# A change to a kernel

A Trainium2 kernel in raw Bass. Each change is traced through the code before it is run; then its result is given, and at the end why.

## The inputs

From the reference program:

~~~python
D_MODEL = 2048
BATCH = 1
SEQ = 512
DEPTH = 1
CHUNK = 64
CONV_WIDTH = D_MODEL
CONV_K = 3
SSM_WIDTH = D_MODEL // 2
SSM_GROUP = 16
SSM_GROUPS = SSM_WIDTH // SSM_GROUP
SSM_STATE = 64
DT_MIN = 0.001
DT_MAX = 0.1
RMS_EPS = 1e-6
_SIZES = (CONV_WIDTH, CONV_WIDTH, CONV_WIDTH, CONV_WIDTH,
          SSM_WIDTH, SSM_WIDTH,
          D_MODEL, D_MODEL)
N_IN = int(sum(_SIZES))
SPLITS = tuple(int(s) for s in np.cumsum(_SIZES)[:-1])
D_MIX = D_MODEL
WIDTH_A = D_MIX // 2
WIDTH_B = D_MIX - WIDTH_A
CHUNK_2 = 128
HEADS_A = 8
DH_A = WIDTH_A // HEADS_A
HEADS_B = 16
DH_B = WIDTH_B // HEADS_B
Q_BLOCK = 128
EPS = 1e-6
SPLIT_SIZES = (WIDTH_A, WIDTH_A, WIDTH_A, WIDTH_B, WIDTH_B, WIDTH_B, WIDTH_B, HEADS_B)
D_IN = sum(SPLIT_SIZES)
_drawn_inputs = setup_inputs
def setup_inputs(seed=0):
    out = dict(first_inputs(seed))
    for name, value in second_inputs(seed + 1).items():
        if name != "x":
            out[name + "_2"] = value
    return out
def setup_inputs(seed=0):
    import zlib
    import numpy as np
    out = dict(_drawn_inputs(seed))
    spreads = {}
    factors = {'norm_g': 5.152,
     'a_re': 64.0,
     'a_im': 64.0,
     'log_dt': 64.0,
     'b_re': 64.0,
     'b_im': 64.0,
     'c_re': 64.0,
     'c_im': 64.0,
     'b_glu': 200.0,
     'b_ada_2': 4.881,
     'ln_v_b_2': 8.0,
     'd_skip': 3.435,
     'w_glu': 4.84,
     'w_out_b': 2.993}
    for name, (base, spread) in spreads.items():
        noise = np.random.default_rng([zlib.crc32(name.encode()), seed]).standard_normal(out[name].shape)
        drawn = base * np.exp(spread * noise) if base else spread * noise
        out[name] = __import__('jax').numpy.asarray(drawn.astype(out[name].dtype))
    for name, factor in factors.items():
        out[name] = (out[name] * factor).astype(out[name].dtype)
    return out
~~~

## The kernel

This version passes the check below. Parts that the changes do not touch are left out, as marked.

~~~python
from collections import deque
import numpy as np
import concourse.bass as bass
from concourse import mybir
F32 = mybir.dt.float32
F32R = mybir.dt.float32r
I32 = mybir.dt.int32
ALU = mybir.AluOpType
ACT = mybir.ActivationFunctionType
AX = mybir.AxisListType.X
S = 512
EPS = 1e-6
KB = 1024
BASE = 16512
MAGIC = 12582912.0
NW = 3
NB = 3
AHEAD = 2
PARAMS = [
    "xT", "w1", "wg", "wa", "wb", "wo", "w2", "wvv", "wf", "w3", "ada", "cols", "are", "aim", "ldt",
    "bstk", "cre", "cim", "wsT", "bsb",
]
COLS = [("g1", 16), ("fg", 16), ("g2", 16), ("fg2", 16), ("cw", 48), ("bglu", 8), ("dsk", 8),
        ("bada", 48), ("c2", 16), ("lng", 8), ("lnb", 8), ("bf", 1)]
class Flow:
    def __init__(self, engines, sems):
        self.engines = engines
        self.sems = sems
        self.count = {e: 0 for e in sems}
        self.seen = {e: {} for e in engines}
# ... lines 31 to 43 left out
    def op(self, eng, fn, *after):
        self._wait(eng, after)
        fn(self.engines[eng]).then_inc(self.sems[eng], 1)
        self.count[eng] += 1
        return self.sems[eng], self.count[eng]
    def quiet(self, eng, fn, *after):
        self._wait(eng, after)
        fn(self.engines[eng])
    def dma(self, slot, fn, *after):
        self._wait("sp", after)
        fn(self.engines["sp"]).then_inc(slot[0], 16)
        slot[1] += 16
        return slot[0], slot[1]
def stream_order(t):
    out = []
    def tiles(tag, w, m):
        for c in range(w.shape[1]):
            out.append((tag, w[m, c]))
# ... lines 62 to 71 left out
    for c in range(16):
        for part in (0, 2, 1, 3):
            for kc in range(2):
                out.append(("a", t["w1"][16 * part + c, kc]))
                if n % 20 < 16 and n < 120:
                    out.append(("ada", t["ada"][n // 20, n % 20]))
                n += 1
    for m in range(16):
# ... lines 80 to 102 left out
def program(nc, t, out):
    sem_names = ["pe", "act", "dve", "pool"]
    fl = Flow({"pe": nc.tensor, "act": nc.scalar, "dve": nc.vector, "pool": nc.gpsimd, "sp": nc.sync},
              {e: nc.alloc_semaphore("s_" + e) for e in sem_names})
    op, quiet = fl.op, fl.quiet
    def slot(name):
        return [nc.alloc_semaphore("d_" + name), 0]
    def at(name, kb, shape, dt=F32):
        return nc.alloc_sbuf_tensor_at(name, shape, dt, offset=BASE + int(kb * KB))
    bank = [nc.alloc_psum_tensor(f"bank{i}", [128, 512], F32) for i in range(8)]
    free = [[] for _ in range(8)]
    scratch = {n: nc.dram_tensor("scr_" + n, [k, 128, 512], F32, kind="Internal").ap()
               for n, k in (("zb", 8), ("ga", 16), ("gb", 16), ("x1", 16))}
    hH, hL = at("hH", 0, [128, 16, 512], F32R), at("hL", 32, [128, 16, 512], F32R)
    MA = at("MA", 0, [128, 16, 512])
    ybH, ybL = at("ybH", 32, [128, 8, 512], F32R), at("ybL", 48, [128, 8, 512], F32R)
    mL = at("mL", 32, [128, 16, 512], F32R)
    X1 = at("X1", 0, [128, 16, 512])
    QA = at("QA", 0, [65, 2, 2, 512])
    KA = at("KA", 8, [65, 2, 2, 512])
    PR = at("PR", 16, [128, 4, 512])
    PT = at("PT", 24, [128, 4, 512])
    WS = at("WS", 0, [128, 8, 128])
    BSB = at("BSB", 4, [128, 8, 128])
    CON = at("CON", 8, [128, 8, 128])
    SQ = at("SQ", 12, [128, 1024])
    MX = at("MX", 16, [128, 2, 512])
    YF = at("YF", 32, [128, 16, 512])
    X2 = at("X2", 0, [128, 16, 512])
    AH, AL = at("AH", 64, [128, 16, 512], F32R), at("AL", 96, [128, 16, 512], F32R)
    XS = at("XS", 96, [128, 16, 512])
    XG = at("XG", 80, [128, 8, 512])
    BH, BL = at("BH", 64, [128, 8, 512], F32R), at("BL", 80, [128, 8, 512], F32R)
    mH = at("mH", 96, [128, 16, 512], F32R)
    h2H, h2L = at("h2H", 64, [128, 16, 512], F32R), at("h2L", 96, [128, 16, 512], F32R)
    yH, yL = at("yH", 64, [128, 16, 512], F32R), at("yL", 96, [128, 16, 512], F32R)
    CB = at("CB", 64, [128, 2, 32, 32])
    CR = at("CR", 72, [128, 2, 32, 16])
    SM = at("SM", 76, [128, 32, 32])
    E0 = at("E0", 80, [128, 2, 32, 32])
    W0 = at("W0", 88, [128, 2, 32, 16])
    BRAW = at("BRAW", 92, [96, 2, 2, 128])
    BSTK = at("BSTK", 94, [96, 2, 2, 128], F32R)
    URAW = at("URAW", 96, [96, 2, 512])
    USTK = at("USTK", 100, [96, 2, 512], F32R)
    TAB = at("TAB", 104, [128, 2, 2, 512])
    V = at("V", 112, [128, 4, 512])
    HH = at("HH", 120, [128, 2, 2, 512])
    YK = at("YK", 64, [128, 16, 512])
    W = at("W", 128, [128, NW, 1024])
    WH, WL = at("WH", 140, [128, NB, 1024], F32R), at("WL", 152, [128, NB, 1024], F32R)
    U = at("U", 164, [128, 8, 512])
    VV = at("VV", 164, [128, 4, 1024])
    SO = at("SO", 180, [128, 2, 512])
    SI = at("SI", 184, [128, 2, 512])
    T = at("T", 188, [128, 4, 512])
    CV = at("CV", 196, [128, 514])
    ACC = at("ACC", 198.25, [128, 1024])
    RS = at("RS", 198.25, [128, 2, 512])
    ncol = sum(n for _, n in COLS)
    PC = at("PC", 202.25, [128, ncol])
    ONE = at("ONE", 203.25, [128, 128])
    IDT = at("IDT", 203.75, [128, 128])
    CAU = at("CAU", 204.25, [128, 128])
    MOD = at("MOD", 204.75, [128, 48])
    SC = at("SC", 205, [128, 16])
    ST = at("ST", 205.25, [128, 80])
    NF = at("NF", 205.75, [16, 512])
    col, k = {}, 0
    for name, n in COLS:
        col[name] = PC[:, k:k + n]
        k += n
    order = stream_order(t)
    wsl = [slot(f"w{i}") for i in range(NW)]
    landed, wfree, parts, used = {}, {}, {}, {}
    state = {"next": 0, "split": 0, "use": 0, "cur": [], "lag": 0}
    ada = {"n": 0, "acc": None, "free": None}
    def fetch(i):
        if i < len(order):
            src = order[i][1]
            landed[i] = fl.dma(wsl[i % NW], lambda e, i=i, src=src: e.dma_start(W[:, i % NW, :], src),
                               wfree.get(i - NW))
    low_on = {"every": 0}
    def ada_chunk(i):
        n = ada["n"]
        cb, kt = n // 16, n % 16
        w, c = W[:, i % NW, :], SC[:, kt:kt + 1]
        if kt == 0:
            m = op("dve", lambda e: e.tensor_scalar(ACC[:, :], w, c, None, ALU.mult),
                   landed[i], ada["free"], ada["c"])
        else:
            m = op("dve", lambda e: e.scalar_tensor_tensor(out=ACC[:, :], in0=w, scalar=c, in1=ACC[:, :],
                                                           op0=ALU.mult, op1=ALU.add),
                   landed[i], ada["acc"])
        ada["acc"] = m
        wfree[i] = m
        ada["n"] += 1
        if kt == 15:
            def reduce(cb=cb, m=m):
                for q in range(8):
                    mm = op("pe", lambda e: e.matmul(bank[3][:, q:q + 1], ACC[:, q * 128:(q + 1) * 128],
                                                     ONE[:, 0:1], start=True, stop=True), m, free[3])
                k0 = cb * 8
                free[3] = [op("dve", lambda e: e.tensor_tensor(MOD[:, k0:k0 + 8], bank[3][:, 0:8],
                                                               col["bada"][:, k0:k0 + 8], ALU.add), mm)]
                ada["free"] = free[3]
                ada["mod"] = free[3]
            ada["due"] = (state["use"] + 3, reduce)
    def prepare():
        i = state["next"]
        if i >= len(order):
            return False
        state["next"] += 1
        if order[i][0] == "ada":
            ada_chunk(i)
        else:
            n = state["split"]
            state["split"] += 1
            b = n % NB
            w, wh, wl = W[:, i % NW, :], WH[:, b, :], WL[:, b, :]
            mh = op("act", lambda e: e.activation(wh, w, ACT.Copy), landed[i], used.get(n - NB))
            who = "pool" if low_on["every"] and n % low_on["every"] == 0 else "dve"
            ml = op(who, lambda e: e.tensor_tensor(wl, w, wh.bitcast(F32), ALU.subtract),
                    mh, landed[i], used.get(n - NB))
            wfree[i] = [mh, ml]
            parts[n] = (b, [mh, ml])
        fetch(i + NW)
        return True
    def chunk():
        n = state["use"]
        state["use"] += 1
        if "due" in ada and ada["due"][0] <= n:
            ada.pop("due")[1]()
        while state["split"] <= n + AHEAD and prepare():
            pass
        return n, parts[n][0], parts[n][1]
    beside = deque()
    debt = [0.0]
    def pump(budget):
        debt[0] += budget
        while beside and debt[0] > 0:
            try:
                cost = next(beside[0])
                debt[0] -= cost
            except StopIteration:
                beside.popleft()
        if not beside:
            debt[0] = 0.0
    def drain_beside():
        while beside:
            pump(1.0)
    BUDGET = {"v": 0.0}
    def products8(b, kc, nch, XH, XL, ready):
        n, s, m = chunk()
        for k8 in range(8):
            k = 8 * kc + k8
            wh, wl = WH[:, s, 128 * k8:128 * k8 + 128], WL[:, s, 128 * k8:128 * k8 + 128]
            first, last = k == 0, k == 8 * nch - 1
            quiet("pe", lambda e: e.matmul(bank[b][:, :], wh, XH[:, k, :], start=first, stop=False),
                  m, ready[k], free[b] if first else None)
            quiet("pe", lambda e: e.matmul(bank[b][:, :], wh, XL[:, k, :], start=False, stop=False))
            def low(e):
                return e.matmul(bank[b][:, :], wl, XH[:, k, :], start=False, stop=last)
            if k8 == 7:
                mark = op("pe", low)
            else:
                quiet("pe", low)
        used[n] = mark
        return mark
    def project(b, nch, XH, XL, ready):
        for kc in range(nch):
            mark = products8(b, kc, nch, XH, XL, ready)
            if kc < nch - 1:
                pump(BUDGET["v"])
        return mark
    ring = {"n": 1}
    def next_bank():
        ring["n"] += 1
        return ring["n"] % 3
    def split(H, L, src, after, war=None):
        mh = op("act", lambda e: e.activation(H, src, ACT.Copy), after, war)
        ml = op("dve", lambda e: e.tensor_tensor(L, src, H.bitcast(F32), ALU.subtract), mh, after, war)
        return [mh, ml]
    d_par = slot("par")
    pc = fl.dma(d_par, lambda e: e.dma_start(PC[:, :], t["cols"]))
    one = op("pool", lambda e: e.memset(ONE[:, :], 1.0))
    z1 = op("pool", lambda e: e.memset(IDT[:, :], 0.0))
    z2 = op("pool", lambda e: e.memset(CAU[:, :], 0.0))
    idt = op("pool", lambda e: e.affine_select(out=IDT[:, :], in_=IDT[:, :], compare_op=ALU.not_equal,
                                               fill=1.0, base=0, pattern=[[-1, 128]],
                                               channel_multiplier=1), z1)
    cau = op("pool", lambda e: e.affine_select(out=CAU[:, :], in_=CAU[:, :], compare_op=ALU.is_ge,
                                               fill=-1e30, base=0, pattern=[[-1, 128]],
                                               channel_multiplier=1), z2)
    dx = [slot(f"x{i}") for i in range(8)]
    fetch(0)
    xin = [fl.dma(dx[i], lambda e, i=i: e.dma_start(XS[:, 2 * i:2 * i + 2, :],
                                                    t["xT"][2 * i:2 * i + 2].rearrange("k p s -> p k s")))
           for i in range(8)]
    for i in range(1, NW):
        fetch(i)
    d_ssm = [slot(f"ssm{i}") for i in range(3)]
    def token_sums(x, b, *after):
        for q in range(4):
            mm = op("pe", lambda e: e.matmul(bank[b][:, q:q + 1], x[:, 128 * q:128 * q + 128], ONE[:, 0:1],
                                             start=True, stop=True), free[b], one, *after)
        return mm
    def inv_rms(i, b, mm, pre=None, times=None):
        r, v, y = R4(i), R4(4), R4(5)
        m = op("dve", lambda e: e.tensor_scalar(v, bank[b][:, 0:4], 1.0 / 2048, EPS if pre is None else 0.0,
                                                ALU.mult, ALU.add), mm)
        free[b] = [m]
        if pre is not None:
            m = op("dve", lambda e: e.tensor_tensor(v, v, pre, ALU.mult), m)
            m = op("dve", lambda e: e.tensor_tensor(v, v, pre, ALU.mult), m)
            m = op("dve", lambda e: e.tensor_scalar(v, v, EPS, None, ALU.add), m)
        m = op("act", lambda e: e.activation(y, v, ACT.Sqrt), m)
        m = op("dve", lambda e: e.reciprocal(r, y), m)
        m = op("dve", lambda e: e.tensor_tensor(y, r, r, ALU.mult), m)
        m = op("dve", lambda e: e.tensor_tensor(y, y, v, ALU.mult), m)
        m = op("dve", lambda e: e.tensor_scalar(y, y, -0.5, 1.5, ALU.mult, ALU.add), m)
        m = op("dve", lambda e: e.tensor_tensor(r, r, y, ALU.mult), m)
        if times is not None:
            m = op("dve", lambda e: e.tensor_tensor(r, r, times, ALU.mult), m)
        return m
    def spread(i, b, *after):
        for q in range(4):
            mm = op("pe", lambda e: e.matmul(bank[b][:, 128 * q:128 * q + 128],
                                             R4(i)[:, q:q + 1].to_broadcast([128, 128]), IDT[:, :],
                                             start=True, stop=True), free[b], idt, *after)
        return mm
    def R4(i):
        return ST[:, 56 + 4 * i:60 + 4 * i]
    prepare()
    acc = None
    tfree = [None, None]
    xg = {}
    for k in range(16):
        tk = T[:, k % 2, :]
        sq = op("act", lambda e, tk=tk, k=k: e.activation(tk, XS[:, k, :], ACT.Square), xin[k // 2], tfree[k % 2])
        if k == 0:
            acc = op("dve", lambda e, tk=tk: e.tensor_copy(SO[:, 0, :], tk), sq)
        else:
            acc = op("dve", lambda e, tk=tk: e.tensor_tensor(SO[:, 0, :], SO[:, 0, :], tk, ALU.add), sq, acc)
        tfree[k % 2] = acc
        if k % 2:
            xg[k] = op("pool", lambda e: e.tensor_scalar(XG[:, k // 2, :], XS[:, k, :], col["g1"][:, k:k + 1],
                                                         None, ALU.mult), xin[k // 2], pc)
    for i in range(2):
        prepare()
    rs = inv_rms(0, 0, token_sums(SO[:, 0, :], 0, acc))
    rs = spread(0, 3, rs)
    rs_sb = op("act", lambda e: e.activation(RS[:, 0, :], bank[3][:, :], ACT.Copy), rs)
    hready = []
    for k in range(16):
        x = XS[:, k, :] if k % 2 == 0 else XG[:, k // 2, :]
        if k % 2 == 0:
            m = op("dve", lambda e: e.scalar_tensor_tensor(out=x, in0=x, scalar=col["g1"][:, k:k + 1],
                                                           in1=RS[:, 0, :], op0=ALU.mult, op1=ALU.mult), rs_sb, pc)
        else:
            m = op("pool", lambda e: e.tensor_tensor(x, x, RS[:, 0, :], ALU.mult), rs_sb, xg[k])
        hready.append(split(hH[:, k, :], hL[:, k, :], x, m))
    free[3] = [rs_sb]
    xs_free = hready[-1]
    ada["free"] = hready[-1]
    ada["c"] = op("act", lambda e: e.activation(SC[:, :], col["c2"], ACT.Silu), pc)
    dve_last = [None]
    def dv(fn, *after):
        dve_last[0] = op("dve", fn, dve_last[0], *after)
        return dve_last[0]
    def ts(o, a, s1, s2, o0, o1=None, *after):
        if o1 is None:
            return dv(lambda e: e.tensor_scalar(o, a, s1, None, o0), *after)
        return dv(lambda e: e.tensor_scalar(o, a, s1, s2, o0, o1), *after)
    def tt(o, a, b, o0, *after):
        return dv(lambda e: e.tensor_tensor(o, a, b, o0), *after)
    def stt(o, a, s, b, o0, o1, *after):
        return dv(lambda e: e.scalar_tensor_tensor(out=o, in0=a, scalar=s, in1=b, op0=o0, op1=o1), *after)
    def exp_steps(dst, x, n, r, sc, *after):
        ts(dst, x, -87.3, 88.7, ALU.max, ALU.min, *after)
        ts(n, dst, 1.4426950408889634, MAGIC, ALU.mult, ALU.add)
        ts(n, n, -MAGIC, None, ALU.add)
        stt(r, n, -0.693359375, dst, ALU.mult, ALU.add)
        stt(r, n, 2.12194440e-4, r, ALU.mult, ALU.add)
        yield 0.5
        ts(dst, r, 1.0 / 5040, None, ALU.mult)
        for c in (1.0 / 720, 1.0 / 120, 1.0 / 24, 1.0 / 6, 0.5, 1.0):
            stt(dst, dst, c, r, ALU.add, ALU.mult)
        yield 0.7
        ts(dst, dst, 1.0, None, ALU.add)
        ts(sc, n, 127.0, 8388608.0, ALU.add, ALU.mult)
        tt(dst, dst, sc.bitcast(F32), ALU.mult)
        stt(dst, x, -87.3, dst, ALU.is_gt, ALU.mult)
        yield 0.5
    def sm(i):
        return SM[:, i, :]
    SMI = at("SMI", 76 + 3.75, [128, 32], I32)
    ssm = {}
    def ssm_params():
        da = fl.dma(d_ssm[0], lambda e: e.dma_start(sm(0), t["are"]))
        db = fl.dma(d_ssm[1], lambda e: e.dma_start(sm(1), t["aim"]))
        dc = fl.dma(d_ssm[2], lambda e: e.dma_start(sm(2), t["ldt"]))
        d_c = slot("cr")
        fl.dma(d_c, lambda e: e.dma_start(CR[:, 0], t["cre"]))
        dcr = fl.dma(d_c, lambda e: e.dma_start(CR[:, 1], t["cim"]))
        cz = op("pool", lambda e: e.memset(CB[:, :, :, :], 0.0))
        yield 0.1
        are, aim, ldt, dt, zr, zi, n, r, mag = (sm(i) for i in range(9))
# ... lines 411 to 414 left out
        m, y, q, y2, sn, cs, aq, sq_, t0 = (sm(i) for i in range(9, 18))
        ts(m, zi, 0.6366197723675814, MAGIC, ALU.mult, ALU.add)
        ts(m, m, -MAGIC, None, ALU.add)
        rest = np.pi / 2
        for i, bits in enumerate((7, 19, 30, 60)):
            part = float(np.floor(rest * 2.0 ** bits) / 2.0 ** bits) if i < 3 else float(rest)
            rest -= part
            stt(y, m, -part, zi if i == 0 else y, ALU.mult, ALU.add)
        ts(q, m, 0.25, MAGIC, ALU.mult, ALU.add)
        ts(q, q, -MAGIC, None, ALU.add)
        stt(q, q, -4.0, m, ALU.mult, ALU.add)
# ... lines 426 to 513 left out
    uready = [None] * 8
    ssm["y"] = [None] * 8
    def ssm_tiles():
# ... lines 517 to 522 left out
        def table(j):
# ... lines 524 to 532 left out
            P = "pool"
# ... lines 534 to 539 left out
        def stack_load(j):
            ut, i, s = j // 4, j % 4, j % 2
            for z in range(3):
                du = fl.dma(dstk[s], lambda e: e.dma_start(URAW[32 * z:32 * z + 32, s, :],
                                                           U[32 * i:32 * i + 32, ut, :]),
                            uready[ut], rawfree[s], xs_free)
            db = fl.dma(dstb[s], lambda e: e.dma_start(BRAW[:, s, :, :], t["bstk"][j]), rawfree[s], xs_free)
            raw[j] = (du, db)
        def stack_high(j):
            s = j % 2
            du, db = raw[j]
            mu = op("act", lambda e: e.activation(USTK[:, s, :], URAW[:, s, :], ACT.Copy), du, stkfree[s])
            mb = op("act", lambda e: e.activation(BSTK[:, s, :, :], BRAW[:, s, :, :], ACT.Copy), db, stkfree[s])
            stk[j] = [mu, mb]
        def stack_low(j):
            s = j % 2
            mu, mb = stk[j]
            ul, bl = USTK[0:32, s, :], BSTK[64:96, s, :, :]
            m1 = op("pool", lambda e: e.tensor_tensor(ul, URAW[0:32, s, :], ul.bitcast(F32), ALU.subtract), mu)
            m2 = op("dve", lambda e: e.tensor_tensor(bl, BRAW[64:96, s, :, :], bl.bitcast(F32), ALU.subtract), mb)
            rawfree[s] = [m1, m2]
            stk[j] = [m1, m2, mu, mb]
        def products(j):
            b = 4 + 2 * (j % 2)
            s = j % 2
            for z in range(2):
                bu[j] = op("pe", lambda e: e.matmul(bank[b + z][:, :], BSTK[:, s, z, :], USTK[:, s, :],
                                                    start=True, stop=True), stk[j], bufree[j % 2])
            stkfree[s] = bu[j]
        def readout(j):
            ut, i = j // 4, j % 4
            o = bank[3][32 * i:32 * i + 32, :]
            quiet("pe", lambda e: e.matmul(o, CB[:, 0, j, :], HH[:, j % 2, 0, :], start=True, stop=False),
                  hm[j], ssm["cb"], free[3])
            hfree[j % 2] = op("pe", lambda e: e.matmul(o, CB[:, 1, j, :], HH[:, j % 2, 1, :],
                                                       start=False, stop=True))
        def skip_term(ut):
            m = op("dve", lambda e: e.scalar_tensor_tensor(out=U[:, ut, :], in0=U[:, ut, :],
                                                           scalar=col["dsk"][:, ut:ut + 1], in1=bank[3][:, :],
                                                           op0=ALU.mult, op1=ALU.add), hfree[1])
            free[3] = [m]
            ssm["y"][ut] = m
# ... lines 582 to 590 left out
        for j in range(32):
# ... lines 592 to 610 left out
            a = op("dve", lambda e: e.tensor_tensor(v[0], v[0], v[1], ALU.add), a, b)
            b = op("dve", lambda e: e.tensor_tensor(v[2], v[2], v[3], ALU.subtract), c2, d)
            yield 1.2
            rb = mag[:, j:j + 1].to_broadcast([128, 512])
# ... lines 615 to 624 left out
            yield 1.2
            f = op("dve", lambda e: e.tensor_tensor(hr, v[0], v[2], ALU.subtract), c2, d, hfree[j % 2])
            f = op("dve", lambda e: e.tensor_tensor(v[0], s, v[1], ALU.mult), f)
            g = op("dve", lambda e: e.tensor_tensor(v[2], c, v[3], ALU.mult))
# ... lines 629 to 631 left out
            dve_last[0] = hm[j]
            yield 3.5
            debt[0] += 2.9
            readout(j)
        yield 3.0
        skip_term(7)
    BUDGET["v"] = 3.2
    beside.append(ssm_params())
    def keep_u(m, b, mk):
        uready[m] = op("act", lambda e: e.activation(U[:, m, :], bank[b][:, :], ACT.Copy), mk)
        free[b] = [uready[m]]
        pump(BUDGET["v"])
    for kc in range(2):
        for b in range(2):
            mk = products8(b, kc, 2, hH, hL, hready)
            if kc == 1:
                keep_u(b, b, mk)
    for m in range(2, 8):
        b = next_bank()
        keep_u(m, b, project(b, 2, hH, hL, hready))
    drain_beside()
    beside.append(ssm_tiles())
    BUDGET["v"] = 4.0
    low_on["every"] = 3
    so = [slot(f"so{i}") for i in range(2)]
    so_free = [None, None]
    so_n = [0]
    def spill(func, b, mk, dst):
        i = so_n[0] % 2
        so_n[0] += 1
        m = op("act", lambda e: e.activation(SO[:, i, :], bank[b][:, :], func), mk, so_free[i], acc)
        free[b] = [m]
        so_free[i] = fl.dma(so[i], lambda e: e.dma_start(dst, SO[:, i, :]), m)
        return so_free[i]
    stored = {}
    for m in range(8):
        b = next_bank()
        mk = project(b, 2, hH, hL, hready)
        stored["zb", m] = spill(ACT.Silu, b, mk, scratch["zb"][m])
        pump(BUDGET["v"])
    for m in range(32):
        b = next_bank()
        mk = project(b, 2, hH, hL, hready)
        which, i = ("ga", m) if m < 16 else ("gb", m - 16)
        stored[which, i] = spill(ACT.Sigmoid, b, mk, scratch[which][i])
        pump(BUDGET["v"])
    drain_beside()
    low_on["every"] = 0
    ssm_done = [ssm["y"][7], hm_last(fl)]
    cvz = op("dve", lambda e: e.memset(CV[:, 0:2], 0.0))
    aready = []
    t1free = t0free = t2free = None
    for c in range(16):
        cv, cg, bg, za = None, None, None, None
        b = next_bank()
        mk = project(b, 2, hH, hL, hready)
        v_ = op("act", lambda e, b=b: e.activation(T[:, 0, :], bank[b][:, :], ACT.Copy), mk, t0free)
        free[b] = [v_]
        b = next_bank()
        mk = project(b, 2, hH, hL, hready)
        m = op("dve", lambda e, b=b: e.tensor_tensor(CV[:, 2:514], bank[b][:, :], T[:, 0, :], ALU.mult), mk, v_)
        t0free = m
        free[b] = [m]
        def w(i, c=c):
            return col["cw"][:, 16 * i + c:16 * i + c + 1]
        o = T[:, 1, :]
        m = op("dve", lambda e, o=o, w=w: e.tensor_scalar(o, CV[:, 0:512], w(0), None, ALU.mult), m, cvz, t1free)
        m = op("dve", lambda e, o=o, w=w: e.scalar_tensor_tensor(out=o, in0=CV[:, 1:513], scalar=w(1), in1=o,
                                                                 op0=ALU.mult, op1=ALU.add), m)
        m = op("dve", lambda e, o=o, w=w: e.scalar_tensor_tensor(out=o, in0=CV[:, 2:514], scalar=w(2), in1=o,
                                                                 op0=ALU.mult, op1=ALU.add), m)
        b = next_bank()
        mk = project(b, 2, hH, hL, hready)
        m = op("dve", lambda e, b=b, o=o: e.tensor_tensor(o, o, bank[b][:, :], ALU.mult), mk, m)
        free[b] = [m]
        b = next_bank()
        mk = project(b, 2, hH, hL, hready)
        z = op("act", lambda e, b=b: e.activation(T[:, 2, :], bank[b][:, :], ACT.Silu), mk, t2free, ssm_done)
        free[b] = [z]
        m = op("dve", lambda e, o=o: e.tensor_tensor(o, o, T[:, 2, :], ALU.mult), m, z)
        t2free = m
        aready.append(split(AH[:, c, :], AL[:, c, :], o, m, ssm_done))
        t1free = aready[-1]
    ybready = [None] * 8
    def yb_parts():
        gl = []
        for i in range(8):
            gl.append(op("act", lambda e, i=i: e.activation(U[:, i, :], U[:, i, :], ACT.Gelu_apprx_tanh),
                         ssm["y"][i]))
        yield 4.0
        for i in range(8):
            ybready[i] = split(ybH[:, i, :], ybL[:, i, :], U[:, i, :], gl[i], mk_h)
            yield 1.2
    mk_h = mk
    beside.append(yb_parts())
    si = [slot(f"si{i}") for i in range(2)]
    si_free = [None, None]
    si_n = [0]
    def load(src, after=None):
        i = si_n[0] % 2
        si_n[0] += 1
        return i, SI[:, i, :], fl.dma(si[i], lambda e: e.dma_start(SI[:, i, :], src), after, si_free[i])
    BUDGET["v"] = 3.0
    ma = []
    for d in range(16):
        i, s_, ld = load(scratch["ga"][d], stored["ga", d])
        b = next_bank()
        mk = project(b, 2, AH, AL, aready)
        m = op("dve", lambda e, b=b, d=d, s_=s_: e.tensor_tensor(MA[:, d, :], bank[b][:, :], s_, ALU.mult), mk, ld)
        free[b] = [m]
        si_free[i] = m
        ma.append(m)
        pump(BUDGET["v"])
    drain_beside()
    mk_a = mk
    bready = []
    tf = [None, None]
    for g in range(8):
        i, s_, ld = load(scratch["zb"][g], stored["zb", g])
        b = next_bank()
        mk = project(b, 1, ybH, ybL, ybready)
        o = T[:, g % 2, :]
        m = op("act", lambda e, b=b, g=g, o=o: e.activation(o, bank[b][:, :], ACT.Sigmoid,
                                                            bias=col["bglu"][:, g:g + 1]), mk, tf[g % 2])
        free[b] = [m]
        m = op("dve", lambda e, g=g, o=o: e.tensor_tensor(o, o, U[:, g, :], ALU.mult), m)
        m = op("dve", lambda e, o=o, s_=s_: e.tensor_tensor(o, o, s_, ALU.mult), m, ld)
        si_free[i] = m
        bready.append(split(BH[:, g, :], BL[:, g, :], o, m, mk_a))
        tf[g % 2] = bready[-1]
    mk_g = mk
    mready = []
    for d in range(16):
        i, s_, ld = load(scratch["gb"][d], stored["gb", d])
        b = next_bank()
        mk = project(b, 1, BH, BL, bready)
        o = T[:, d % 2, :]
        m = op("dve", lambda e, b=b, o=o, s_=s_: e.tensor_tensor(o, bank[b][:, :], s_, ALU.mult), mk, ld, tf[d % 2])
        free[b] = [m]
        si_free[i] = m
        m = op("dve", lambda e, o=o, d=d: e.tensor_tensor(o, o, MA[:, d, :], ALU.add), m, ma[d])
        mready.append(split(mH[:, d, :], mL[:, d, :], o, m, [mk_a, mk_g]))
        tf[d % 2] = mready[-1]
    a1, a2 = SO[:, 0, :], SO[:, 1, :]
    mk_b = mk
    g2s = ST[:, 0:16]
    gm = op("dve", lambda e: e.tensor_scalar(g2s, MOD[:, 16:32], 1.0, None, ALU.add), ada["mod"])
    gm = op("dve", lambda e: e.tensor_tensor(g2s, g2s, col["g2"], ALU.mult), gm)
    x1raw, yk, s1, s2 = [], [], None, None
    tq = [None, None]
    for d in range(16):
        i, s_, ld = load(t["xT"][d])
        b = next_bank()
        mk = project(b, 2, mH, mL, mready)
        x = X1[:, d, :]
        m = op("dve", lambda e, b=b, x=x, s_=s_: e.tensor_tensor(x, bank[b][:, :], s_, ALU.add), mk, ld)
        free[b] = [m]
        si_free[i] = m
        x1raw.append(m)
        yk.append(op("pool", lambda e: e.tensor_scalar(YK[:, d, :], x, col["fg"][:, d:d + 1], g2s[:, d:d + 1],
                                                       ALU.mult, ALU.mult), m, gm, mk_b))
        q1 = op("act", lambda e, x=x: e.activation(T[:, 2, :], x, ACT.Square), m, tq[0])
        q2 = op("act", lambda e, x=x, d=d: e.activation(T[:, 3, :], x, ACT.Square, scale=col["fg"][:, d:d + 1]),
                m, tq[1])
        if d == 0:
            s1 = op("dve", lambda e: e.tensor_copy(a1, T[:, 2, :]), q1, so_free)
            s2 = op("dve", lambda e: e.tensor_copy(a2, T[:, 3, :]), q2, so_free)
        else:
            s1 = op("dve", lambda e: e.tensor_tensor(a1, a1, T[:, 2, :], ALU.add), q1, s1)
            s2 = op("dve", lambda e: e.tensor_tensor(a2, a2, T[:, 3, :], ALU.add), q2, s2)
        tq = [s1, s2]
    mk_o = mk
    free[4] = ssm_done
    m1, m2 = token_sums(a1, 3, s1), token_sums(a2, 4, s2)
    r1 = inv_rms(0, 3, m1)
    r2 = inv_rms(1, 4, m2, pre=R4(0), times=R4(0))
    free[5] = ssm_done
    sp2, sp1 = spread(1, 4, r2), spread(0, 5, r1)
    rc2 = op("act", lambda e: e.activation(RS[:, 1, :], bank[4][:, :], ACT.Copy), sp2)
    h2ready, tf = [], [None] * 4
    for k in range(16):
        o = T[:, k % 4, :]
        sh = MOD[:, k:k + 1]
        m = op("dve" if k % 2 == 0 else "pool",
               lambda e: e.tensor_tensor(o, YK[:, k, :], RS[:, 1, :], ALU.mult), rc2, yk[k], tf[k % 4], s1, s2)
        mh = op("act", lambda e: e.activation(h2H[:, k, :], o, ACT.Identity, bias=sh), m, mk_b)
        ml = op("dve", lambda e: e.scalar_tensor_tensor(out=h2L[:, k, :], in0=o, scalar=sh,
                                                        in1=h2H[:, k, :].bitcast(F32), op0=ALU.add,
                                                        op1=ALU.subtract), mh, m, mk_o)
        h2ready.append([mh, ml])
        tf[k % 4] = [mh, ml]
    h2_all = tf
    free[4] = [rc2]
    x1out = [None, None]
    dx1 = [slot(f"dx1{i}") for i in range(2)]
    def residual():
        rc1 = op("act", lambda e: e.activation(RS[:, 0, :], bank[5][:, :], ACT.Copy), sp1)
        free[5] = [rc1]
        for k in range(16):
            x = X1[:, k, :]
            m = op("dve", lambda e: e.scalar_tensor_tensor(out=x, in0=x, scalar=col["fg"][:, k:k + 1],
                                                           in1=RS[:, 0, :], op0=ALU.mult, op1=ALU.mult),
                   rc1, x1raw[k], q2, yk[k])
            x1out[k % 2] = fl.dma(dx1[k % 2], lambda e: e.dma_start(scratch["x1"][k], x), m, x1out[k % 2])
            yield 0.6
    WF = at("WF", 32, [128, 16, 16])
    WFH, WFL = at("WFH", 33, [128, 16, 16], F32R), at("WFL", 34, [128, 16, 16], F32R)
    dwf = slot("wf")
    wf = fl.dma(dwf, lambda e: e.dma_start(WF[:, :, :], t["wf"]), mk_o)
    wfp = split(WFH[:, :, :], WFL[:, :, :], WF[:, :, :], wf, mk_o)
    fps = bank[3][0:16, :]
    EI = at("EI", 196, [16, 512], I32)
    nf = {}
    def forget():
        x, a, b_, c_ = (T[0:16, i, :] for i in range(4))
        n16, e16 = RS[0:16, 0, :], RS[0:16, 1, :]
        bf = col["bf"][0:16, 0:1]
        m = ts(x, fps, bf, None, ALU.add, None, fm, h2_all)
        free[3] = [m]
        stt(a, x, -1.0, x, ALU.mult, ALU.min)
        yield 1.0
        yield from exp_steps(b_, a, n16, c_, EI[:, :])
        yield 8.0
        ts(a, b_, 2.0, None, ALU.add)
        dv(lambda e: e.reciprocal(a, a))
        tt(a, a, b_, ALU.mult)
        tt(c_, a, a, ALU.mult)
        yield 3.0
        ts(b_, c_, 1.0 / 15, None, ALU.mult)
        for n in (13, 11, 9, 7, 5, 3):
            stt(b_, b_, 1.0 / n, c_, ALU.add, ALU.mult)
            yield 0.7
        stt(b_, b_, 1.0, a, ALU.add, ALU.mult)
        ts(x, x, 0.0, None, ALU.min)
        stt(x, b_, -2.0, x, ALU.mult, ALU.add)
        yield 2.0
        ts(x, x, -1.0, None, ALU.mult)
        ones = ONE[0:16, 0:1].to_broadcast([16, 512])
        nf["m"] = dv(lambda e: e.tensor_tensor_scan(NF[:, :], ones, x, 0.0, ALU.mult, ALU.add))
        yield 1.6
    def seq_project(half, dst, func, war):
        bs = [0, 1, 2, 7]
        for kc in range(8):
            n, s, m = chunk()
            for k2 in range(2):
                k = 2 * kc + k2
                wh, wl = WH[:, s, 512 * k2:512 * k2 + 512], WL[:, s, 512 * k2:512 * k2 + 512]
                for q in range(4):
                    b = bs[q]
                    o = slice(128 * q, 128 * q + 128)
                    quiet("pe", lambda e, b=b, o=o, k=k, wh=wh: e.matmul(bank[b][:, :], h2H[:, k, o], wh,
                                                                         start=k == 0, stop=False),
                          m, h2ready[k], free[b] if k == 0 else None)
                    quiet("pe", lambda e, b=b, o=o, k=k, wl=wl: e.matmul(bank[b][:, :], h2H[:, k, o], wl,
                                                                         start=False, stop=False))
                    mark = op("pe", lambda e, b=b, o=o, k=k, wh=wh: e.matmul(bank[b][:, :], h2L[:, k, o], wh,
                                                                             start=False, stop=k == 15))
                    if k == 15:
                        ev = op("act", lambda e, b=b, q=q: e.activation(
                            dst[:, q, 512 * half:512 * half + 512], bank[b][:, :], func), mark, war)
                        free[b] = [ev]
            used[n] = mark
            pump(BUDGET["v"])
        return ev
    free[6] = free[7] = ssm_done
    BUDGET["v"] = 3.0
    beside.append(residual())
    seq_project(0, VV, ACT.Copy, mk_g)
    for k in range(16):
        f_, l_ = k == 0, k == 15
        quiet("pe", lambda e, k=k, f_=f_: e.matmul(fps, WFH[:, k, :], h2H[:, k, :],
                                                   start=f_, stop=False), wfp, h2ready[k], free[3])
        quiet("pe", lambda e, k=k: e.matmul(fps, WFH[:, k, :], h2L[:, k, :], start=False, stop=False))
        if l_:
            fm = op("pe", lambda e, k=k: e.matmul(fps, WFL[:, k, :], h2H[:, k, :], start=False, stop=True))
        else:
            quiet("pe", lambda e, k=k: e.matmul(fps, WFL[:, k, :], h2H[:, k, :], start=False, stop=False))
    beside.append(forget())
    vb = seq_project(1, VV, ACT.Copy, mk_g)
    drain_beside()
    dka = [slot(f"ka{i}") for i in range(2)]
    qa1 = op("pool", lambda e: e.memset(QA[64:65, :, :, :], 1.0), x1out)
    att_free = [None, None]
    prfree = [None]
    ptfree = [None]
    AB = [4, 5, 6, 7]
    yready = {}
    stat = {"n": 0}
    finished = set()
    def attend(j, ready, gate):
        buf = j % 2
        osum = None
        for hh in range(2):
# ... lines 925 to 928 left out
            for q in range(4):
                w = 128 * (q + 1)
                b = AB[q]
                mm = op("pe", lambda e, q=q, w=w, b=b: e.matmul(bank[b][:, 0:w], QA[p, buf, hh, 128 * q:128 * q + 128],
                                                                KA[p, buf, hh, 0:w], start=True, stop=True),
                        ready, free[b])
                den.append(mm)
            if hh == 1:
                att_free[buf] = mm
            probs = []
            for q in range(4):
# ... lines 940 to 952 left out
                m = op("dve", lambda e, q=q, w=w, rsum=rsum: e.tensor_scalar(PR[:, q, 0:w], PR[:, q, 0:w], rsum,
                                                                             None, ALU.mult), m)
                probs.append(m)
                yield 1.0
            yield 1.5
            yield 3.0
            pts = []
            for kt in range(4):
# ... lines 961 to 965 left out
                c0 = 128 * kt
                who = "act" if kt % 2 == 0 else "dve"
                if who == "act":
                    m = op("act", lambda e, b=b, c0=c0, kt=kt: e.activation(PT[:, kt, c0:512], bank[b][:, c0:512],
                                                                            ACT.Copy), mm, ptfree[0])
                else:
                    m = op("dve", lambda e, b=b, c0=c0, kt=kt: e.tensor_copy(PT[:, kt, c0:512], bank[b][:, c0:512]),
# ... lines 973 to 986 left out
        free[3] = [m]
# ... lines 988 to 996 left out
        mk = project(b, 2, h2H, h2L, h2ready)
# ... lines 998 to 1004 left out
        free[b] = [ms[-1]]
        pump(BUDGET["v"])
        b = next_bank()
        mk = project(b, 2, h2H, h2L, h2ready)
# ... lines 1009 to 1011 left out
        free[b] = [ms[-1]]
# ... lines 1013 to 1018 left out
        mk = project(b, 2, h2H, h2L, h2ready)
# ... lines 1020 to 1022 left out
        free[b] = [gt]
        pump(BUDGET["v"])
        beside.append(attend(j, [*ms, kd, qa1], (g_, gt)))
    SGU = {}
# ... lines 1027 to 1032 left out
        mk = project(b, 2, h2H, h2L, h2ready)
        mu_ = op("act", lambda e: e.activation(u_, bank[b][:, :], ACT.Gelu), mk, sgfree[i], nf["m"])
        free[b] = [mu_]
        pump(BUDGET["v"])
        b = next_bank()
        mk = project(b, 2, h2H, h2L, h2ready)
        mg_ = op("act", lambda e: e.activation(g_, bank[b][:, :], ACT.Silu), mk, sgfree[i])
        free[b] = [mg_]
# ... lines 1041 to 1049 left out
    si_free = [*gate_free]
# ... lines 1051 to 1133 left out
        mk = gates(h)
    mk_p = mk
    while 7 not in yready:
# ... lines 1137 to 1139 left out
    acc = None
# ... lines 1141 to 1145 left out
        mk = project(b, 2, yH, yL, ysplit)
# ... lines 1147 to 1150 left out
        free[b] = [m]
        si_free[i] = m
# ... lines 1153 to 1169 left out
    for sem, value in finals:
        nc.sync.wait_ge(sem, value)
def hm_last(fl):
    return fl.sems["pe"], fl.count["pe"]
mm_last = hm_last
def lay_out(i):
    import numpy as _np
    f = _np.ascontiguousarray
    def chan(w):
        k, n = w.shape
        return f(w.reshape(k // 1024, 8, 128, n // 128, 128).transpose(3, 0, 2, 1, 4)).reshape(
            n // 128, k // 1024, 128, 1024)
    def col(v):
        return v.reshape(-1, 128).T
    w1 = i["w_in"][0]
# ... lines 1185 to 1187 left out
    bf = _np.zeros((128, 1), _np.float32)
# ... lines 1189 to 1194 left out
    def b_rows(b):
        o = _np.zeros((8, 4, 2, 16, 2, 64), _np.float32)
        v = b[0].reshape(8, 4, 2, 64, 16)
        for g in range(2):
            o[:, :, g, :, g, :] = v[:, :, g].transpose(0, 1, 3, 2)
        return o.reshape(32, 32, 128)
    def c_rows(c):
        return f(c[0].reshape(32, 2, 16, 64).transpose(1, 3, 0, 2)).reshape(128, 32, 16)
    return {
# ... lines 1204 to 1210 left out
        "bstk": f(_np.tile(_np.stack([b_rows(i["b_re"]), b_rows(i["b_im"])], axis=2), (1, 3, 1, 1))),
# ... lines 1212 to 1215 left out
def kernel(**inputs):
# ... lines 1217 to 1222 left out
    t = {n: nc.dram_tensor("in_" + n, arrays[n].shape, _mybir.dt.float32, kind="ExternalInput").ap() for n in PARAMS}
    out = nc.dram_tensor("out_y", (16, 128, 512), _mybir.dt.float32, kind="ExternalOutput").ap()
# ... lines 1225 to 1229 left out
~~~

## The check

Each version is built for the chip and then run in the instruction-level simulator with its race detector on. The run must end, and the outputs must be finite and agree with the reference within bounds. A version can fail by a data race, a semaphore race, a deadlock, NaN or inf, wrong values, a read of memory that it has not written, or a refusal by the build. The simulator fills memory that was never written with NaN and refuses most reads of bytes that still belong to an earlier tile.

## Change 1, to the kernel above

~~~diff
--- before.py
+++ after.py
@@ -131,7 +131,6 @@
     X2 = at("X2", 0, [128, 16, 512])
     AH, AL = at("AH", 64, [128, 16, 512], F32R), at("AL", 96, [128, 16, 512], F32R)
     XS = at("XS", 96, [128, 16, 512])
-    XG = at("XG", 80, [128, 8, 512])
     BH, BL = at("BH", 64, [128, 8, 512], F32R), at("BL", 80, [128, 8, 512], F32R)
     mH = at("mH", 96, [128, 16, 512], F32R)
     h2H, h2L = at("h2H", 64, [128, 16, 512], F32R), at("h2L", 96, [128, 16, 512], F32R)
@@ -168,6 +167,7 @@
     SC = at("SC", 205, [128, 16])
     ST = at("ST", 205.25, [128, 80])
     NF = at("NF", 205.75, [16, 512])
+    RSA = at("RSA", 205.75, [128, 512])
     col, k = {}, 0
     for name, n in COLS:
         col[name] = PC[:, k:k + n]
@@ -295,12 +295,12 @@
                                                fill=-1e30, base=0, pattern=[[-1, 128]],
                                                channel_multiplier=1), z2)
     dx = [slot(f"x{i}") for i in range(8)]
-    fetch(0)
-    xin = [fl.dma(dx[i], lambda e, i=i: e.dma_start(XS[:, 2 * i:2 * i + 2, :],
-                                                    t["xT"][2 * i:2 * i + 2].rearrange("k p s -> p k s")))
-           for i in range(8)]
-    for i in range(1, NW):
-        fetch(i)
+    xin = []
+    for i in range(8):
+        if i in (0, 1, 4):
+            fetch({0: 0, 1: 1, 4: 2}[i])
+        xin.append(fl.dma(dx[i], lambda e: e.dma_start(XS[:, 2 * i:2 * i + 2, :],
+                                                       t["xT"][2 * i:2 * i + 2].rearrange("k p s -> p k s"))))
     d_ssm = [slot(f"ssm{i}") for i in range(3)]
     def token_sums(x, b, *after):
         for q in range(4):
@@ -333,37 +333,25 @@
         return mm
     def R4(i):
         return ST[:, 56 + 4 * i:60 + 4 * i]
-    prepare()
     acc = None
-    tfree = [None, None]
-    xg = {}
-    for k in range(16):
-        tk = T[:, k % 2, :]
-        sq = op("act", lambda e, tk=tk, k=k: e.activation(tk, XS[:, k, :], ACT.Square), xin[k // 2], tfree[k % 2])
-        if k == 0:
-            acc = op("dve", lambda e, tk=tk: e.tensor_copy(SO[:, 0, :], tk), sq)
-        else:
-            acc = op("dve", lambda e, tk=tk: e.tensor_tensor(SO[:, 0, :], SO[:, 0, :], tk, ALU.add), sq, acc)
-        tfree[k % 2] = acc
-        if k % 2:
-            xg[k] = op("pool", lambda e: e.tensor_scalar(XG[:, k // 2, :], XS[:, k, :], col["g1"][:, k:k + 1],
-                                                         None, ALU.mult), xin[k // 2], pc)
-    for i in range(2):
-        prepare()
-    rs = inv_rms(0, 0, token_sums(SO[:, 0, :], 0, acc))
-    rs = spread(0, 3, rs)
-    rs_sb = op("act", lambda e: e.activation(RS[:, 0, :], bank[3][:, :], ACT.Copy), rs)
+    tfree = [None] * 4
     hready = []
     for k in range(16):
-        x = XS[:, k, :] if k % 2 == 0 else XG[:, k // 2, :]
-        if k % 2 == 0:
-            m = op("dve", lambda e: e.scalar_tensor_tensor(out=x, in0=x, scalar=col["g1"][:, k:k + 1],
-                                                           in1=RS[:, 0, :], op0=ALU.mult, op1=ALU.mult), rs_sb, pc)
+        if k in (0, 2, 8):
+            prepare()
+        x, g1, tk = XS[:, k, :], col["g1"][:, k:k + 1], T[:, k % 4, :]
+        mh = op("act", lambda e: e.activation(hH[:, k, :], x, ACT.Identity, scale=g1), xin[k // 2], pc)
+        ml = op("dve", lambda e: e.scalar_tensor_tensor(out=hL[:, k, :], in0=x, scalar=g1,
+                                                        in1=hH[:, k, :].bitcast(F32), op0=ALU.mult,
+                                                        op1=ALU.subtract), xin[k // 2], pc, mh)
+        hready.append([mh, ml])
+        sq = op("act", lambda e: e.activation(tk, x, ACT.Square), xin[k // 2], tfree[k % 4])
+        if k == 0:
+            acc = op("pool", lambda e: e.tensor_copy(SO[:, 0, :], tk), sq)
         else:
-            m = op("pool", lambda e: e.tensor_tensor(x, x, RS[:, 0, :], ALU.mult), rs_sb, xg[k])
-        hready.append(split(hH[:, k, :], hL[:, k, :], x, m))
-    free[3] = [rs_sb]
-    xs_free = hready[-1]
+            acc = op("pool", lambda e: e.tensor_tensor(SO[:, 0, :], SO[:, 0, :], tk, ALU.add), sq, acc)
+        tfree[k % 4] = acc
+    xs_free = [*hready[-1], sq, acc]
     ada["free"] = hready[-1]
     ada["c"] = op("act", lambda e: e.activation(SC[:, :], col["c2"], ACT.Silu), pc)
     dve_last = [None]
@@ -638,18 +626,24 @@
     BUDGET["v"] = 3.2
     beside.append(ssm_params())
     def keep_u(m, b, mk):
-        uready[m] = op("act", lambda e: e.activation(U[:, m, :], bank[b][:, :], ACT.Copy), mk)
+        uready[m] = op("dve", lambda e: e.tensor_tensor(U[:, m, :], bank[b][:, :], RSA[:, :], ALU.mult), mk, rsa)
         free[b] = [uready[m]]
         pump(BUDGET["v"])
     for kc in range(2):
         for b in range(2):
             mk = products8(b, kc, 2, hH, hL, hready)
-            if kc == 1:
-                keep_u(b, b, mk)
+            if (kc, b) == (0, 1):
+                sums = token_sums(SO[:, 0, :], 3, acc)
+                rs = inv_rms(0, 3, sums)
+            if (kc, b) == (1, 0):
+                mk0 = mk
+    rsa = op("act", lambda e: e.activation(RSA[:, :], bank[3][:, :], ACT.Copy), spread(0, 3, rs))
+    free[3] = [rsa]
+    keep_u(0, 0, mk0)
+    keep_u(1, 1, mk)
     for m in range(2, 8):
         b = next_bank()
         keep_u(m, b, project(b, 2, hH, hL, hready))
-    drain_beside()
     beside.append(ssm_tiles())
     BUDGET["v"] = 4.0
     low_on["every"] = 3
@@ -659,8 +653,10 @@
     def spill(func, b, mk, dst):
         i = so_n[0] % 2
         so_n[0] += 1
-        m = op("act", lambda e: e.activation(SO[:, i, :], bank[b][:, :], func), mk, so_free[i], acc)
+        m = op("dve", lambda e: e.tensor_tensor(SO[:, i, :], bank[b][:, :], RSA[:, :], ALU.mult), mk, rsa,
+               so_free[i], sums)
         free[b] = [m]
+        m = op("act", lambda e: e.activation(SO[:, i, :], SO[:, i, :], func), m)
         so_free[i] = fl.dma(so[i], lambda e: e.dma_start(dst, SO[:, i, :]), m)
         return so_free[i]
     stored = {}
@@ -678,11 +674,12 @@
     drain_beside()
     low_on["every"] = 0
     ssm_done = [ssm["y"][7], hm_last(fl)]
+    RSS = SI[:, 1, :]
+    rss = op("dve", lambda e: e.tensor_tensor(RSS, RSA[:, :], RSA[:, :], ALU.mult), rsa)
     cvz = op("dve", lambda e: e.memset(CV[:, 0:2], 0.0))
     aready = []
     t1free = t0free = t2free = None
     for c in range(16):
-        cv, cg, bg, za = None, None, None, None
         b = next_bank()
         mk = project(b, 2, hH, hL, hready)
         v_ = op("act", lambda e, b=b: e.activation(T[:, 0, :], bank[b][:, :], ACT.Copy), mk, t0free)
@@ -692,6 +689,7 @@
         m = op("dve", lambda e, b=b: e.tensor_tensor(CV[:, 2:514], bank[b][:, :], T[:, 0, :], ALU.mult), mk, v_)
         t0free = m
         free[b] = [m]
+        m = op("dve", lambda e: e.tensor_tensor(CV[:, 2:514], CV[:, 2:514], RSS, ALU.mult), m, rss)
         def w(i, c=c):
             return col["cw"][:, 16 * i + c:16 * i + c + 1]
         o = T[:, 1, :]
@@ -706,8 +704,11 @@
         free[b] = [m]
         b = next_bank()
         mk = project(b, 2, hH, hL, hready)
-        z = op("act", lambda e, b=b: e.activation(T[:, 2, :], bank[b][:, :], ACT.Silu), mk, t2free, ssm_done)
+        z = op("dve", lambda e: e.tensor_tensor(T[:, 2, :], bank[b][:, :], RSA[:, :], ALU.mult), mk, t2free, rsa,
+               ssm_done)
         free[b] = [z]
+        z = op("act", lambda e: e.activation(T[:, 2, :], T[:, 2, :], ACT.Silu), z)
+        z = op("pool", lambda e: e.tensor_tensor(T[:, 2, :], T[:, 2, :], RSA[:, :], ALU.mult), z, rsa)
         m = op("dve", lambda e, o=o: e.tensor_tensor(o, o, T[:, 2, :], ALU.mult), m, z)
         t2free = m
         aready.append(split(AH[:, c, :], AL[:, c, :], o, m, ssm_done))
@@ -725,7 +726,7 @@
     mk_h = mk
     beside.append(yb_parts())
     si = [slot(f"si{i}") for i in range(2)]
-    si_free = [None, None]
+    si_free = [None, aready[-1]]
     si_n = [0]
     def load(src, after=None):
         i = si_n[0] % 2
@@ -809,7 +810,7 @@
     sp2, sp1 = spread(1, 4, r2), spread(0, 5, r1)
     rc2 = op("act", lambda e: e.activation(RS[:, 1, :], bank[4][:, :], ACT.Copy), sp2)
     h2ready, tf = [], [None] * 4
-    for k in range(16):
+    def modulated(k):
         o = T[:, k % 4, :]
         sh = MOD[:, k:k + 1]
         m = op("dve" if k % 2 == 0 else "pool",
@@ -820,7 +821,8 @@
                                                         op1=ALU.subtract), mh, m, mk_o)
         h2ready.append([mh, ml])
         tf[k % 4] = [mh, ml]
-    h2_all = tf
+    for k in range(4):
+        modulated(k)
     free[4] = [rc2]
     x1out = [None, None]
     dx1 = [slot(f"dx1{i}") for i in range(2)]
@@ -846,7 +848,7 @@
         x, a, b_, c_ = (T[0:16, i, :] for i in range(4))
         n16, e16 = RS[0:16, 0, :], RS[0:16, 1, :]
         bf = col["bf"][0:16, 0:1]
-        m = ts(x, fps, bf, None, ALU.add, None, fm, h2_all)
+        m = ts(x, fps, bf, None, ALU.add, None, fm, tf)
         free[3] = [m]
         stt(a, x, -1.0, x, ALU.mult, ALU.min)
         yield 1.0
@@ -873,6 +875,8 @@
         bs = [0, 1, 2, 7]
         for kc in range(8):
             n, s, m = chunk()
+            while len(h2ready) < min(16, 2 * kc + 6):
+                modulated(len(h2ready))
             for k2 in range(2):
                 k = 2 * kc + k2
                 wh, wl = WH[:, s, 512 * k2:512 * k2 + 512], WL[:, s, 512 * k2:512 * k2 + 512]
@@ -910,7 +914,7 @@
     vb = seq_project(1, VV, ACT.Copy, mk_g)
     drain_beside()
     dka = [slot(f"ka{i}") for i in range(2)]
-    qa1 = op("pool", lambda e: e.memset(QA[64:65, :, :, :], 1.0), x1out)
+    qa1 = op("pool", lambda e: e.memset(QA[64:65, :, :, :], 1.0), x1out, h2ready[15])
     att_free = [None, None]
     prfree = [None]
     ptfree = [None]
~~~

### Trace

1. Hunks in order.
- `XG` goes. `RSA` arrives at 205.75 KiB, [128,512], at the same offset as `NF`.
- Weight fetches 0, 1, 2 are interleaved with the eight x loads.
- The prologue writes `hH`/`hL` from x·g1 without 1/rms. Squares pass through four `T` slots and are summed on pool in `SO[:,0]`. `xs_free` is widened.
- `keep_u` moves to DVE and multiplies by `RSA`. Sums, rms and spread go to bank 3 inside the first product loops. One `drain_beside()` goes.
- `spill` scales on DVE, then activates in place.
- `RSS` sits in `SI[:,1]`. The conv product is scaled by it, and z by `RSA` twice. `si_free[1]` starts as `aready[-1]`.
- The 16-trip h2 loop becomes `modulated(k)`: four at once, the rest inside `seq_project`. `h2_all` becomes `tf`, and `qa1` gains `h2ready[15]`.

2. Space. `RSA` ends at 16512 + 207.75·1024 = 16512 + 212736 = 229248 bytes. A partition has 224·1024 = 229376, so 128 bytes remain. `NF` already had 2 KiB per partition there, and `ST` ends at 205.25 KiB + 320 B, below 205.75. The space holds.

3. Does `NF` collide with `RSA`? `NF` is written by the scan in `forget`, on DVE. The last `RSA` reader is the pool multiply of z at c=15, and the DVE multiply after it waits on `z`. The scan is later on DVE, so the pool read is ordered before it.

4. Load order. i=0 issues fetch 0, i=1 fetch 1, i=4 fetch 2. All are queued on SP before any `prepare()`, so `landed[0..2]` exist. `prepare()` at k=0, 2, 8 makes three calls, as many as before `ada["c"]` was set in the old code. The later `fetch(3)` waits on `wfree[0]`, whose producers (ACT copy, DVE subtract) are emitted at k=0 before it. The lambdas run at once inside `fl.dma`, so `i` is right.

5. Prologue by trips. At k=0 ACT writes `hH[:,0]` with `scale=g1` after `xin[0], pc`. DVE writes `hL` after `mh`. `sq` goes to `T[0]` and pool copies it to `SO[:,0]`. At k=4 `sq` waits `tfree[0]`, the pool op of k=0. At k=15 the slot is 3. Pool adds wait the prior `acc`. Is a pointer scale legal? It is a [128,1] SBUF operand, and the Trainium skill (ScalarE: Activation LUTs) gives scale as an immediate or a per-partition pointer. Pool touches only SBUF.

6. Who guards `XS` before URAW, TAB, V and HH overwrite it? Readers are ACT (`mh`, `sq`) and DVE (`ml`). `xs_free` holds the last of each and `acc`, which suits the `stack_load` DMAs. For compute writers, ACT passes `rsa`, which follows PE's wait on DVE's `rs`, and DVE's first `keep_u` waits `mk0`, by which PE has waited for every `ml`. Pool writers depend on unseen waits (lines 524 to 539 left out). The old even-k `split` also read `XS` on DVE, and pool's `acc` already covers ACT's `sq(15)`. With `XG` gone, 80 to 96 KiB has no earlier owner.

7. Bank 3. After products (0,1), `token_sums` writes columns 0 to 3 once `acc` is done. `inv_rms` sets `free[3]` to the DVE read. `spread` waits that and `rs`, `rsa` reads the bank, and `free[3]=[rsa]`. The spread result is r(token) in every partition, written before any `RSA` read, since `keep_u` and `spill` wait `rsa`. An ada reduce in between would wait `free[3]` and set it again.

8. Can the stall on `rsa` deadlock DVE? Chunks 0 to 3 serve the four products. Splits 0 to 2 come from the prologue; chunk 1 emits split 3 (waiting `used[0]`), then `inv_rms`, and chunks 2 and 3 emit splits 4 and 5 before `keep_u`. `inv_rms` waits only PE work after chunk 1. Split 4 waits `used[1]`, and split 5 waits `used[2]`, whose chunk needs split 2. Spread comes after chunk 3 on PE. Nothing waits on its own successor.

9. `keep_u(0,0,mk0)` uses the mark of bank 0's kc=1 product; bank 1 uses the last `mk`. DVE has one PSUM input and one SBUF input, which is legal. `free[b]` carries the read, so PE returns to banks 0 and 1 only afterwards. The ring gives bank 2 first.

10. Dropped drain. `beside` is a deque and `pump` consumes `beside[0]` until it stops, so `ssm_params` still ends before `ssm_tiles` begins. The drain after the 32 gates remains, ahead of `ssm_done`. Does `T[2]`/`T[3]` use in the left-out tiles meet the prologue's pool reads? Every such op is emitted after the first `keep_u`, and an ACT or DVE op among them is by then ordered after `acc` through PE.

11. `spill`. DVE writes `SO[i]` after `so_free[i]` and `sums`; `sums` is the PE read of `SO[:,0]`, itself after `acc`. ACT works in place after `m`, and the DMA follows ACT. The next use of slot i waits that DMA.

12. Conv arithmetic. Raw v times raw gate times `RSS` = r² gives the normalised product before the taps, as it must, since r differs between tokens. The raw third product lacks one r; `T[2]` becomes silu(z·r)·r and supplies it. z's four steps DVE, ACT, pool, DVE each wait the previous, and `t2free` guards the next trip. `CV` in place waits `m, rss`, and the tap waits that new `m`. `U`, `zb`, `ga` and `gb` are each multiplied by one r. The values agree.

13. `RSS` in `SI[:,1]`: no load has used `SI` yet. The last reader is DVE at c=15, before the `ml` in `aready[-1]`; load number 1 waits it through `si_free[1]`. Load 0 uses slot 0, which `RSS` does not touch.

14. `modulated` in `seq_project`. At kc=0 `h2ready` grows from 4 to 6 and PE uses 0, 1; at kc=3 to 12, using 6, 7; at kc=5 to 16; at kc=7 nothing, using 14, 15. PE's entries always exist. DVE cycle: the split of chunk n+2 waits `used[n-1]`, which needs entries up to 2kc-1, while 2kc+4 are already emitted. No cycle. `h2H[k]` overlies `YK[k]` only, and `mh` waits the reading `m`.

15. Interleaving with `residual`. It writes `RS[:,0]` and `X1`; `modulated` reads `RS[:,1]` and `YK`. `forget` is queued only after `seq_project(0)`, so `tf` then holds k=12 to 15, the last users of all four `T` slots, and its own ops wait them. `qa1` waits the x1 DMAs and `h2ready[15]`. Whether left-out lines still name `h2_all`, `xg` or `rs_sb` cannot be seen.

16. Weighing. No fault was found in the printed lines. The riskiest new access is `RSS` in `SI[:,1]` against the first load into that slot, closed by `si_free = [None, aready[-1]]`; next is the late `modulated`, closed by `while len(h2ready) < min(16, 2 * kc + 6)`. A residual doubt rests on hidden ssm lines and would appear as a data race. The forecast is a pass.

Verdict before the run: it passes the check (chance of passing: 82 in 100).

### Result

The version passed the check.

## Why change 1 passed

A near version failed with a data race:

~~~text
RaceCondition: Serialization hazard (Pool instruction with Q7 core 4 writing SBUF partitions 64-79 then Pool instruction with Q7 core 0 writing SBUF partitions 64-79): the earlier instruction is Pool instruction #318 and engine Pool is only synchronized with Pool instructions through #316 when the current instruction issues; two Q7 cores both reading, or both writing, the same 16 SBUF partitions at the same time can corrupt data and hang the Pool engine (seen on trn2 hardware). Make the Pool engine wait for the earlier instruction's completion before it issues the current one.
Earlier instruction:
[cut]
~~~

From that version to this one:

~~~diff
--- before.py
+++ after.py
@@ -915,5 +915,5 @@
     drain_beside()
     dka = [slot(f"ka{i}") for i in range(2)]
-    qa1 = op("pool", lambda e: e.memset(QA[64:65, :, :, :], 1.0), x1out)
+    qa1 = op("pool", lambda e: e.memset(QA[64:65, :, :, :], 1.0), x1out, h2ready[15])
     att_free = [None, None]
     prfree = [None]
~~~

The place that could break is `qa1`, the Pool memset of `QA[64:65, :, :, :]`. Its operand starts at partition 64, so Q7 core 0 writes partitions 64-79. In a 128-partition `modulated` multiply on Pool, core 4 writes them. The message states the rule: Pool must wait for the earlier instruction's completion. The GPSIMD page agrees that consecutive Pool instructions are no barrier between cores.

Before the change, all sixteen h2 trips were emitted ahead of `residual`. The residual's DVE op followed `ml` of k=15 on DVE, and `ml` waits the Pool multiply, so `x1out` covered it. Now `residual` costs 16·0.6 = 9.6 against a budget of 3.0 per pump, so it ends by the fourth pump, at kc=3. By then `modulated` has reached only k=11, and k=13 and k=15 come later.

The near version waited on `x1out` alone. The message says synced through #316, hazard at #318; likely these are k=11 and k=15, the message naming no k.

Adding `h2ready[15]` closes it: its `mh` and `ml` both wait the k=15 Pool op, and Pool's counter then covers k=13 as well.

The trace in hindsight. The forecast was right. Step 15 touched the deciding line, "`qa1` waits the x1 DMAs and `h2ready[15]`", but named no Pool hazard behind it; step 16 then ranked `RSS` in `SI[:,1]` and the late `modulated` as riskiest and never ranked `qa1`. Why `x1out` no longer suffices was not traced.

Step 8 is false in "`inv_rms` waits only PE work": it also runs `ACT.Sqrt` on ACT, and its reciprocal waits that. Step 1 is false in placing the spread "inside the first product loops": `spread(0, 3, rs)` is emitted after them, as step 8 itself says.

Steps 6, 15 and 16 left doubts on unprinted lines. The passing run shows no fault from them in the simulator; the chip was not run.

To carry over. When work on Pool is moved later, past a wait that used to cover it, check each later Pool instruction whose operand starts at another partition: a wait or an explicit drain must still cover every earlier Pool op with which it would have two different Q7 cores both reading, or both writing, the same 16 partitions.
